# A change to a kernel

A Trainium2 kernel in raw Bass. Each change is traced through the code before it is run; then its result is given, and at the end why.

## The inputs

From the reference program:

~~~python
D_MODEL = 1024
BATCH = 1
SEQ = 128
DEPTH = 2
DEC_BATCH = 1
DEC_SEQ = 128
PAST_LEN = 128
GRID_W = 64
HEAD_DIM = 64
W_GROUP = D_MODEL // 4
H_GDN = W_GROUP // HEAD_DIM
H_RET = W_GROUP // HEAD_DIM
H_NAT = W_GROUP // HEAD_DIM
SC_WIDTH = W_GROUP
GDN_CONV = 3
SC_CONV = 3
CHUNK = 64
WIN_ROWS = 8
WIN_COLS = 16
QBLOCK = 128
ROPE_BASE = 10000.0
N_GROUPS = 4
EXPERTS_PER_GROUP = 8
N_EXPERTS = N_GROUPS * EXPERTS_PER_GROUP
TOP_K = 2
EXPERT_FF = 256
EPS = 1e-6
IN_SIZES = (3 * W_GROUP, W_GROUP, 2 * H_GDN, 2 * H_GDN, 3 * W_GROUP, W_GROUP, 3 * W_GROUP, 3 * SC_WIDTH)
IN_WIDTH = 3 * W_GROUP + W_GROUP + 4 * H_GDN + 4 * W_GROUP + 3 * W_GROUP + 3 * SC_WIDTH
kernel_name = 'hybrid_diffusion_parallel_heads_step'
~~~

The reference program's inputs, by name, type and shape:

~~~text
x_prompt: float32 [1, 128, 1024]
x_sample: float32 [1, 128, 1024]
state_gdn: float32 [1, 2, 2, 4, 64, 64]
state_ret: float32 [1, 2, 2, 4, 64, 64]
cache_nat_k: float32 [1, 2, 128, 4, 64]
cache_nat_v: float32 [1, 2, 128, 4, 64]
c: float32 [1, 1024]
c_ctx: float32 [1024]
ada_w: float32 [2, 1024, 6144]
ada_b: float32 [2, 6144]
norm_mix_w: float32 [2, 1024]
norm_ffn_w: float32 [2, 1024]
w_in: float32 [2, 1024, 3600]
gdn_conv_w: float32 [2, 3, 768]
gdn_a_log: float32 [2, 2, 4]
gdn_dt_bias: float32 [2, 2, 4]
gdn_norm_w: float32 [2, 64]
ret_gamma_logit: float32 [2, 2, 4]
nat_q_norm_w: float32 [2, 64]
nat_k_norm_w: float32 [2, 64]
nat_rpb: float32 [2, 4, 15, 31]
sc_conv_w: float32 [2, 3, 256]
w_out: float32 [2, 1024, 1024]
router_group_w: float32 [2, 1024, 4]
router_group_b: float32 [2, 4]
router_expert_w: float32 [2, 1024, 32]
router_expert_b: float32 [2, 32]
moe_w_gate: float32 [2, 32, 1024, 256]
moe_w_up: float32 [2, 32, 1024, 256]
moe_w_down: float32 [2, 32, 256, 1024]
~~~

## The kernel

This version passes the check below. Parts that the changes do not touch are left out, as marked.

~~~python
import math
from contextlib import ExitStack
import numpy as np
import concourse.bass as bass
from concourse import mybir
F32 = mybir.dt.float32
I32 = mybir.dt.int32
F32R = mybir.dt.float32r
ACT = mybir.ActivationFunctionType
ALU = mybir.AluOpType
AX = mybir.AxisListType
P = 128
D_MODEL, DEPTH = 1024, 2
KT = D_MODEL // P
NS = 2
TOK = NS * P
HEADS, HD = 4, 64
GRID_W, WIN_ROWS, WIN_COLS = 64, 8, 16
N_GROUPS, PER_GROUP, FF = 4, 8, 256
N_EXPERTS = N_GROUPS * PER_GROUP
QUAD, CAP = 4, 32
QUADS = N_EXPERTS // QUAD
GATE_UP, DOWN, DOWN_LAST = 0, 3, 2
PIECES = 2
PIECE_LANDINGS = {GATE_UP: 2 * QUADS, DOWN: QUADS, DOWN_LAST: 1}
ROUTER = N_GROUPS + N_EXPERTS
EPS = 1e-6
BIG = 1e30
QK_SCALE = HD ** -0.5
LEVELS = 7
RING, SLOT = 4, 6144
ADA_SLOTS, IN_SLOTS, OUT_SLOTS = 8, 5, 3
HEAD_SLOTS = ADA_SLOTS + IN_SLOTS + OUT_SLOTS
ADA_TILES = 6
ADA_FIRST = 3
ADA_UNITS = ADA_TILES * KT
def ada_piece(s, level):
    own = ADA_FIRST + (2 if s == 0 else 4)
    if level < 0:
        return own, 0, 2 * ADA_UNITS // 3
    if level == 0:
        return own, 2 * ADA_UNITS // 3, ADA_UNITS // 3
    if s == 0:
        return ADA_FIRST + 3, (level - 1) * (ADA_UNITS // 6), ADA_UNITS // 6
    return None, 0, 0
def inverse_count(s, level, g, transposed, lowest):
    per_group = 4 * (LEVELS - 1 - lowest) + 2
    if level == LEVELS - 1:
        return s * per_group + per_group - 1 + g
    return s * per_group + 4 * (level - lowest) + 2 * g + 1 + transposed
def slot_base(l, j):
    return l * (16 * HEAD_SLOTS // RING + 16 * PIECE_LANDINGS.get(j, 0))
def head_landed(l, n):
    return slot_base(l, n % RING) + 16 * (n // RING + 1)
def piece_landed(l, q, i):
    turns = {GATE_UP: 2 * (q + 1), DOWN: q + 1, DOWN_LAST: 1}[i]
    return slot_base(l, i) + 16 * HEAD_SLOTS // RING + 16 * turns
def ada_load(i):
    return i if i < ADA_FIRST else i + IN_SLOTS
def in_load(i):
    return ADA_FIRST + i
def out_load(i):
    return ADA_SLOTS + IN_SLOTS + i
TOKCOLS = 16 + 2 * HEADS * HD
OUT_TILES = (4, 2, 2)
assert HEAD_SLOTS % RING == 0 and QUAD * CAP == P and QUAD * SLOT == RING * SLOT
def layout(*parts):
    at, out = 0, {}
    for name, width in parts:
        out[name] = slice(at, at + width)
        at += width
    return out, at
CONST, CONST_W = layout(
# ... lines 74 to 77 left out
PARAM, PARAM_W = layout(
# ... lines 79 to 82 left out
ARENA, ARENA_W = layout(
# ... lines 84 to 86 left out
GROUP_W = 8 * 512
PER = dict(
# ... lines 89 to 102 left out
    ga_mm=16, ga_act=8, ga_dve=8, st_mm=8, st_act=8, silu=8, act_dve=8, tr_mm=8, act_t=8,
    d_mm=8, y_act=8, y_dve=8, sc_mm=8, piece_mm=PIECES * QUADS, y_mm=4,
)
def build_trunk(nc, src, dst):
    with ExitStack() as ctx:
        def sb(name, *shape):
            return ctx.enter_context(nc.sbuf_tensor(name, list(shape), F32))
        def two_types(name, *shape):
            with nc.sbuf_tensor(name, list(shape), F32) as plain:
                pass
            rounded = ctx.enter_context(nc.sbuf_tensor(name + "_r", list(shape), F32R))
            return plain, rounded
        with nc.sbuf_tensor("ring_all", [P, RING * SLOT], F32) as ring_all:
            pass
        ring, ring_r = zip(*(two_types(f"ring{j}", P, SLOT) for j in range(RING)))
        xT = sb("xT", P, KT, TOK)
        hT, hT_r = two_types("hT", P, KT, TOK)
# ... lines 120 to 146 left out
        most = ctx.enter_context(nc.sbuf_tensor("most", [P, 1], I32))
        ps = ctx.enter_context(nc.psum_tensor("ps", [P, 8, 512], F32))
        sem = {name: ctx.enter_context(nc.semaphore(name)) for name in PER}
        slot_in = [ctx.enter_context(nc.semaphore(f"slot_in{j}")) for j in range(RING)]
        const_in = ctx.enter_context(nc.semaphore("const_in"))
        cond_in = ctx.enter_context(nc.semaphore("cond_in"))
        cond_zero = ctx.enter_context(nc.semaphore("cond_zero"))
        cond_e = ctx.enter_context(nc.semaphore("cond_silu"))
        state_out = ctx.enter_context(nc.semaphore("state_out"))
        kv_out = ctx.enter_context(nc.semaphore("kv_out"))
        y_out = ctx.enter_context(nc.semaphore("y_out"))
        gen = {name: ctx.enter_context(nc.semaphore("gen_" + name))
               for name in ("go", "in", "gu", "silu", "act", "tr", "t")}
        chain_dve = ctx.enter_context(nc.semaphore("chain_dve"))
        chain_act = ctx.enter_context(nc.semaphore("chain_act"))
        def C(name):
            return const[:, CONST[name]]
        def Q(name):
            return param[:, PARAM[name]]
        def A(name):
            return arena[:, ARENA[name]]
        def bc(ap, *shape):
            return ap.broadcast_to([P, *shape])
# ... lines 170 to 186 left out
        def group(g, part):
            at = g0 + g * GROUP_W + part * 512
            return arena[:, at:at + 512].rearrange("p (h c) -> p h c", h=HEADS)
# ... lines 190 to 194 left out
        MOE, MOE_W = layout(
            ("norm2", 2048), ("ht", 2 * D_MODEL), ("sel", 2 * N_EXPERTS * CAP), ("selw", 2 * N_EXPERTS * CAP), ("xg", 2 * D_MODEL),
            ("sel_t", 2 * TOK), ("g_silu", FF), ("gat", FF), ("act_t", FF), ("ysb", D_MODEL),
            ("mask", 2 * N_EXPERTS), ("rank", 2 * N_EXPERTS), ("gen_t", 2 * TOK))
        assert MOE_W <= ARENA_W
        def M(name):
            return arena[:, MOE[name]]
        h_lo = hT_r[:]
        ph_hi, pw_hi = (arena_r[:, ARENA["gpad"]].rearrange("p (k t) -> p k t", k=KT),
                        [arena_r[:, at:at + 2048].rearrange("p (k n) -> p k n", k=KT) for at in (ARENA["norm"].start, ARENA["npad"].start)])
        ht = M("ht").rearrange("p (s n) -> p s n", s=2)
        sel, selw = (M(name).rearrange("p (s e c) -> p s e c", s=2, e=N_EXPERTS) for name in ("sel", "selw"))
        sel_cols, selw_cols = (M(name).rearrange("p (s n) -> p s n", s=2) for name in ("sel", "selw"))
        xg = M("xg").rearrange("p (b k c) -> p b k c", b=2, k=KT)
        sel_t = M("sel_t").rearrange("p (b t) -> p b t", b=2)
        g_silu, gat, act_t, ysb = M("g_silu"), M("gat"), M("act_t"), M("ysb")
        mask, rank = (M(name).rearrange("p (s e) -> p s e", s=2) for name in ("mask", "rank"))
        gen_t = M("gen_t").rearrange("p (k t) -> p k t", k=2)
        piece_at = {GATE_UP: slice(0, QUAD * 4096), DOWN: slice(QUAD * 4096, QUAD * SLOT)}
        def up_gate(e, k):
            slot = ring_all[:, piece_at[GATE_UP]].rearrange("p (e w k n) -> p e w k n", e=QUAD, w=2, k=KT)
            return slot[:, e, :, k, :]
        def down_rows(kk, e, half):
            slot = ring_all[:, piece_at[DOWN]].rearrange("p (e k h n) -> p e k h n", e=QUAD, k=2, h=2)
            return slot[:, e, kk, half, :]
        norm2 = arena[:, 0:2048]
        nat_s = norm[:, 0:1536]
        nat_t = A("raw")[:, 0:1536]
        ef = arena[:, ARENA["sb"].start:ARENA["sb"].start + 512].rearrange("p (h c) -> p h c", h=HEADS)
        eb = arena[:, ARENA["sb"].start + 512:ARENA["sb"].start + 1024].rearrange("p (h c) -> p h c", h=HEADS)
        qx = arena[:, ARENA["ub"].start:ARENA["ub"].start + 512].rearrange("p (d j c) -> p d j c", d=2, j=2)
        ret_a = norm[:, 0:1024].rearrange("p (s h c) -> p s h c", s=2, h=HEADS)
        ret_kd = norm[:, 1024:1536].rearrange("p (d n) -> p d n", d=2)
        upto = [C("upto_f"), C("upto_b")]
        after = [C("after_f"), C("after_b")]
        s_gdn = Q("s_gdn").rearrange("p (d j c) -> p d j c", d=2, j=2)
        s_ret = Q("s_ret").rearrange("p (d j c) -> p d j c", d=2, j=2)
        ck = Q("ck").rearrange("p (h c) -> p h c", h=HEADS)
        cv = Q("cv").rearrange("p (h c) -> p h c", h=HEADS)
        def bank(b, width=512):
            return ps[:, b, 0:width]
        def heads(ap):
            return ap.rearrange("p (h c) -> p h c", h=HEADS)
        def unit_slot(v):
            return 1 + v // 3, slice(v % 3 * 2 * P, (v % 3 + 1) * 2 * P)
        def tiles768(ap, cols):
            return ap.rearrange("p (k n) -> p k n", k=KT)[:, :, cols]
        def proj_bank(u):
            return (u + 2) % 8
        block = ctx.enter_context(nc.Block())
        def rise(layer, name, n):
            return layer * PER[name] + n
        class Links:
            def __init__(self):
                self.count = 0
            def next(self):
                self.count += 1
                return self.count
            def restart(self):
                self.count = 0
        @block.sync
        def _(sp):
            sp.dma_start(condT, src["condT"]).then_inc(cond_in, 16)
            def ring_in(n, what):
                rows, width = what
                sp.dma_start(ring[n % RING][:, 0:width], rows).then_inc(slot_in[n % RING], 16)
            loads = [None] * HEAD_SLOTS
            for i in range(ADA_SLOTS):
                loads[ada_load(i)] = ("ada_w", i, SLOT, "ada_mm", i + 1)
            for i in range(IN_SLOTS):
                loads[in_load(i)] = ("w_feat", i - 1, SLOT, "proj_mm", 3 * i + 3)
            loads[in_load(0)] = ("w_tok", None, KT * TOKCOLS, "proj_mm", 3)
            for i in range(OUT_SLOTS):
                loads[out_load(i)] = ("w_out", sum(OUT_TILES[:i]) * KT * P, OUT_TILES[i] * KT * P, "out_mm", i + 1)
            def head_slot(l, i):
                name, part, width, _, _ = loads[i]
                if name == "w_tok":
                    return src[name][l], width
                if name == "w_out":
                    return src[name][l][:, part:part + width], width
                return src[name][l, part], width
            def slot_free(l, i):
                if i < HEAD_SLOTS:
                    _, _, _, name, n = loads[i]
                    sp.wait_ge(sem[name], rise(l, name, n))
                else:
                    sp.wait_ge(sem["piece_mm"], rise(l, "piece_mm", i - HEAD_SLOTS + 1))
            gate_up_to = ring_all[:, piece_at[GATE_UP]].rearrange("p (e r) -> p e r", e=QUAD)
            down_to = ring_all[:, piece_at[DOWN]].rearrange("p (e r) -> p e r", e=QUAD)
            def gate_up_in(four, pair):
                e2 = slice(2 * pair, 2 * pair + 2)
                sp.dma_start(gate_up_to[:, e2, :], four[e2, :, 0:4096].rearrange("e p r -> p e r")).then_inc(slot_in[GATE_UP], 16)
            def down_in(four):
                sp.dma_start(down_to, four[:, :, 4096:SLOT].rearrange("e p r -> p e r")).then_inc(slot_in[DOWN], 16)
            def down_half_in(four, kk, piece):
                half = slice(kk * D_MODEL, (kk + 1) * D_MODEL)
                sp.dma_start(down_to[:, :, half], four[:, :, 4096:SLOT][:, :, half].rearrange("e p r -> p e r")).then_inc(slot_in[piece], 16)
            for l in range(DEPTH):
                for i in range(HEAD_SLOTS):
                    if i >= RING:
                        slot_free(l, i - RING)
                    elif l > 0:
                        slot_free(l - 1, HEAD_SLOTS + (QUADS - 1) * PIECES + int(piece_at[DOWN].start < (i + 1) * SLOT))
                    ring_in(i, head_slot(l, i))
                    if l == 0 and i == 0:
                        sp.dma_start(xT[:], src["xT"]).then_inc(const_in, 16)
                        sp.dma_start(const[:], src["const"]).then_inc(const_in, 16)
                    if i == RING - 1:
                        if l > 0:
                            sp.wait_ge(sem["layer_done"], l + 1)
                        sp.dma_start(param[:], src["param"][l]).then_inc(sem["param_dma"], 16)
                four = src["moe"][l, 0:QUAD]
                slot_free(l, HEAD_SLOTS - RING)
                slot_free(l, HEAD_SLOTS - RING + 1)
                gate_up_in(four, 0)
                slot_free(l, HEAD_SLOTS - RING + 2)
                gate_up_in(four, 1)
                slot_free(l, HEAD_SLOTS - RING + 3)
                down_in(four)
                for q in range(1, QUADS):
                    four = src["moe"][l, q * QUAD:(q + 1) * QUAD]
                    sp.wait_ge(sem["piece_mm"], rise(l, "piece_mm", PIECES * (q - 1) + 1))
                    gate_up_in(four, 0)
                    gate_up_in(four, 1)
                    sp.wait_ge(sem["piece_mm"], rise(l, "piece_mm", PIECES * q))
                    if q < QUADS - 1:
                        down_in(four)
                    else:
                        down_half_in(four, 0, DOWN)
                        down_half_in(four, 1, DOWN_LAST)
            sp.wait_ge(sem["layer_done"], DEPTH + 1)
            sp.dma_start(dst["yT"], xT[:]).then_inc(y_out, 16)
            sp.wait_ge(y_out, 16)
        @block.tensor
        def _(pe):
            mm = nc.tensor.matmul
            def in_slot(l, i):
                pe.wait_ge(slot_in[i % RING], head_landed(l, i))
            with pe.Fori(0, DEPTH) as l:
                pe.wait_ge(cond_e, 1)
                pe.wait_ge(sem["layer_done"], rise(l, "layer_done", 1))
                def ada(i, bank_in, units=range(ADA_UNITS)):
                    if units[0] == 0:
                        in_slot(l, ada_load(i))
                    slot = ring[ada_load(i) % RING][:]
                    for u in units:
                        m, k = divmod(u, KT)
                        lead = 2 * (ADA_TILES - 1 - m)
                        j = 32 * (k % 4)
                        last = mm(ps[j:j + 32, bank_in, 0:P], condp[:, k, lead:lead + 32], slot[:, k * 768 + m * P:k * 768 + (m + 1) * P],
                                  start=u < 4, stop=u >= ADA_UNITS - 4, tile_position=(0, j), skip_group_check=True)
                    if units[-1] == ADA_UNITS - 1:
                        last.then_inc(sem["ada_mm"], 1)
                def ada_transpose(i, bank_out):
                    pe.wait_ge(const_in, 32)
                    pe.wait_ge(sem["ada_row"], rise(l, "ada_row", i + 1))
                    mm(ps[:, bank_out, 0:2 * ADA_TILES], adarow[:], C("fold"),
                       start=True, stop=True).then_inc(sem["ada_tr"], 1)
                def norm_sum(squares, part, bank_in, tiles):
                    pe.wait_ge(sem["norm_sq"], rise(l, "norm_sq", part))
                    for k in tiles:
                        last = mm(bank(bank_in, TOK), C("ones"), squares[:, k * TOK:(k + 1) * TOK], start=k == 0, stop=k == KT - 1)
                    if tiles[-1] == KT - 1:
                        last.then_inc(sem["norm_mm"], 1)
# ... lines 359 to 371 left out
                pe.wait_ge(sem["h_dve"], rise(l, "h_dve", 1))
                slot = ring[in_load(0) % RING][:]
                in_slot(l, in_load(0))
                for s in range(NS):
                    for k in range(KT):
                        last = mm(bank(proj_bank(s)), hT[:, k, s * P:(s + 1) * P],
                                  slot[:, k * TOKCOLS + 16:(k + 1) * TOKCOLS], start=k == 0, stop=k == KT - 1)
                    last.then_inc(sem["proj_mm"], 1)
                for s in range(NS):
                    for k in range(KT):
                        last = mm(ps[:, proj_bank(2), 16 * s:16 * s + 16], hT[:, k, s * P:(s + 1) * P],
                                  slot[:, k * TOKCOLS:k * TOKCOLS + 16], start=k == 0, stop=k == KT - 1)
                last.then_inc(sem["proj_mm"], 1)
                free_of = {8: ("proj_dve", 1), 9: ("proj_dve", 2), 10: ("proj_dve", 3), 11: ("proj_act", 1),
# ... lines 386 to 478 left out
                def half_blocks(out, h, left, right):
                    for c in range(2):
                        part = slice(HD * c, HD * (c + 1))
                        last = mm(ps[part, out, h * P + HD * c:h * P + HD * (c + 1)], left[:, h, part], right[:, h, part],
                                  start=True, stop=True, tile_position=(0, HD * c), skip_group_check=True)
                    return last
                for s in range(NS):
# ... lines 486 to 592 left out
                    for j in range(2):
                        parts = [(group(g, 7)[:, 2 * j + i, :], group(g, 1)[:, 2 * j + i, :]) for g in range(2) for i in range(2)]
                        if s == 1:
                            parts += [(s_gdn[:, d, j, :], qdec[:, d, j, :]) for d in range(2)]
                        for n, (v, p) in enumerate(parts):
                            last = mm(ps[:, 6, j * P:(j + 1) * P], v, p, start=n == 0, stop=n == len(parts) - 1)
                    last.then_inc(sem["go_mm"], 1)
# ... lines 600 to 612 left out
                first = [sum(OUT_TILES[:i]) for i in range(OUT_SLOTS + 1)]
                for i, tiles in enumerate(OUT_TILES):
                    in_slot(l, out_load(i))
                    slot = ring[out_load(i) % RING][:]
                    for m in range(tiles):
                        f = first[i] + m
                        for k in range(KT):
                            at = (k * tiles + m) * P
                            last = mm(ps[:, f // 2, (f % 2) * TOK:(f % 2 + 1) * TOK], slot[:, at:at + P],
                                      hT[:, k, :], start=k == 0, stop=k == KT - 1)
                    last.then_inc(sem["out_mm"], 1)
# ... lines 624 to 634 left out
                for s in range(NS):
                    for half in range(2):
                        for k in range(4):
                            last = nc.tensor.transpose(ps[:, 2 + 2 * s + half, k * P:(k + 1) * P], hT[:, 4 * half + k, s * P:(s + 1) * P], ident)
                        last.then_inc(sem["ht_mm"], 1)
                pe.wait_ge(sem["route_oh"], rise(l, "route_oh", 1))
# ... lines 641 to 644 left out
                mm(ps[:, 1, 64:96], C("ones"), mask[:, 1], start=False, stop=True).then_inc(sem["rank_mm"], 1)
                def piece_here(q, i):
                    pe.wait_ge(slot_in[i], piece_landed(l, q, i))
                def gather(q):
                    pe.wait_ge(sem["sel"], rise(l, "sel", q // 2 + 1))
                    for half in range(2):
                        for k in range(4):
                            for s in range(NS):
                                at = (4 * half + k) * P
                                last = mm(ps[:, 5 + half, k * P:(k + 1) * P], ht[:, s, at:at + P], sel_cols[:, s, q * P:(q + 1) * P],
                                          start=s == 0, stop=s == 1)
                        last.then_inc(sem["ga_mm"], 1)
                def weights_turned(q):
                    pe.wait_ge(sem["selw"], rise(l, "selw", q // 2 + 1))
                    if q > 0:
                        pe.wait_ge(sem["st_act"], rise(l, "st_act", q))
                    for s in range(NS):
                        last = nc.tensor.transpose(ps[:, 7, TOK + s * P:TOK + (s + 1) * P], selw_cols[:, s, q * P:(q + 1) * P], ident)
                    last.then_inc(sem["st_mm"], 1)
                def gate_up(q):
                    pe.wait_ge(sem["ga_act"], rise(l, "ga_act", q + 1))
                    pe.wait_ge(sem["ga_dve"], rise(l, "ga_dve", q + 1))
                    piece_here(q, GATE_UP)
                    for k in range(KT):
                        for e in range(QUAD):
                            rows = slice(CAP * e, CAP * (e + 1))
                            last = mm(ps[rows, 4, :].rearrange("p (w n) -> p w n", w=2), xg[:, q % 2, k, rows], up_gate(e, k),
                                      start=k == 0, stop=k == KT - 1, tile_position=(0, CAP * e), skip_group_check=True)
                    last.then_inc(sem["piece_mm"], 1)
                def down(q):
                    for kk in range(2):
                        if kk == 0:
                            piece_here(q, DOWN)
                        elif q == QUADS - 1:
                            piece_here(q, DOWN_LAST)
                        for half in range(2):
                            for e in range(QUAD):
                                rows = slice(CAP * e, CAP * (e + 1))
                                last = mm(ps[rows, 5 + half, :], act_t[:, kk * P + CAP * e:kk * P + CAP * (e + 1)], down_rows(kk, e, half),
                                          start=kk == 0, stop=kk == 1, tile_position=(0, CAP * e), skip_group_check=True)
                            if kk == 1 and half == 0:
                                last.then_inc(sem["d_mm"], 1)
                    last.then_inc(sem["piece_mm"], 1)
                def scatter(q):
                    for f in range(KT):
# ... lines 690 to 694 left out
                        last = mm(ps[:, f // 2, (f % 2) * TOK:(f % 2 + 1) * TOK], ysb[:, f * P:(f + 1) * P], sel_t[:, q % 2, :],
                                  start=q == 0 and f % 2 == 0, stop=q == QUADS - 1, skip_group_check=True)
                        if q == QUADS - 1 and f % 2:
                            last.then_inc(sem["y_mm"], 1)
                    if q < QUADS - 1:
                        last.then_inc(sem["sc_mm"], 1)
                pe.wait_ge(const_in, 32)
                pe.wait_ge(sem["flag"], rise(l, "flag", 1))
                fullest = pe.value_load(most[0:1, 0:1], min_val=0, max_val=TOK)
                with pe.If(fullest < CAP + 1):
                    pe.wait_ge(sem["ht_act"], rise(l, "ht_act", 4))
                    gather(0)
                    weights_turned(0)
                    for q in range(QUADS):
                        gate_up(q)
                        if q < QUADS - 1:
                            gather(q + 1)
                            weights_turned(q + 1)
                        pe.wait_ge(sem["act_dve"], rise(l, "act_dve", q + 1))
                        pe.wait_ge(sem["st_act"], rise(l, "st_act", min(q + 2, QUADS)))
                        for kk in range(2):
                            last = nc.tensor.transpose(ps[:, 7, kk * P:(kk + 1) * P], gat[:, kk * P:(kk + 1) * P], ident)
                        last.then_inc(sem["tr_mm"], 1)
                        pe.wait_ge(sem["act_t"], rise(l, "act_t", q + 1))
                        if q < QUADS - 1:
                            pe.wait_ge(sem["ga_act"], rise(l, "ga_act", q + 2))
                            pe.wait_ge(sem["ga_dve"], rise(l, "ga_dve", q + 2))
                        down(q)
                        scatter(q)
                    pe.sem_inc(sem["sc_mm"], 1)
                with pe.Else():
                    pe.wait_ge(sem["ht_act"], rise(l, "ht_act", 4))
                    pe.wait_ge(sem["selw"], rise(l, "selw", 4))
                    for q in range(QUADS - 1):
                        for i in (GATE_UP, DOWN):
                            piece_here(q, i)
                            pe.sem_inc(sem["piece_mm"], 1)
                    for i in (GATE_UP, DOWN, DOWN_LAST):
                        piece_here(QUADS - 1, i)
                    pe.sem_inc(gen["go"], 1)
                    for b in range(4):
                        mm(bank(b), C("zeros"), const[:, 0:512], start=True, stop=True, skip_group_check=True)
                    w_gu = ring[0][:, 0:4096].rearrange("p (w k n) -> p k w n", w=2, k=KT)
                    w_d = ring[0][:, 4096:6144].rearrange("p (k n) -> p k n", k=2)
                    with pe.Fori(0, N_EXPERTS) as e:
                        pe.wait_ge(gen["in"], 16)
                        pe.sem_clear(gen["in"])
                        for s in range(NS):
                            for k in range(KT):
                                last = mm(bank(4 + s).rearrange("p (w n) -> p w n", w=2), hT[:, k, s * P:(s + 1) * P], w_gu[:, k],
# ... lines 745 to 747 left out
                        for s in range(NS):
                            for kk in range(2):
                                last = nc.tensor.transpose(ps[:, 7, kk * TOK + s * P:kk * TOK + (s + 1) * P],
                                                           xg[:, s, kk, :], ident)
                        last.then_inc(gen["tr"], 1)
                        pe.wait_ge(gen["t"], e + 1)
                        for f in range(KT):
                            for kk in range(2):
                                last = mm(ps[:, f // 2, (f % 2) * TOK:(f % 2 + 1) * TOK], w_d[:, kk, f * P:(f + 1) * P], gen_t[:, kk, :],
                                          start=False, stop=True, skip_group_check=True)
                        last.then_inc(gen["go"], 1)
                    pe.wait_ge(gen["go"], N_EXPERTS + 1)
                    for name in gen:
                        pe.sem_clear(gen[name])
                    pe.sem_inc(sem["piece_mm"], PIECES)
                    for name in ("ga_mm", "st_mm", "tr_mm", "d_mm", "sc_mm", "y_mm"):
                        pe.sem_inc(sem[name], PER[name])
        @block.scalar
        def _(act):
# ... lines 767 to 771 left out
            with act.Fori(0, DEPTH) as l:
# ... lines 773 to 775 left out
                def square_sums():
                    at = 0
                    for i, tiles in enumerate(OUT_TILES):
                        act.wait_ge(sem["res_dve"], rise(l, "res_dve", i + 1))
                        go(norm2[:, at * TOK:(at + tiles) * TOK], xT[:, at:at + tiles, :].rearrange("p k t -> p (k t)"),
                           ACT.Square).then_inc(sem["norm_sq"], 1)
                        at += tiles
                def inverse_rms(n):
                    act.wait_ge(sem["norm_mm"], rise(l, "norm_mm", n))
                    go(rstd[:], bank(1 if n == 1 else 5, TOK), ACT.Ln, bias=EPS, scale=1.0 / D_MODEL).then_inc(chain_act, 1)
                    act.wait_ge(chain_act, links.next())
                    go(rstd[:], rstd[:], ACT.Exp, scale=-0.5).then_inc(sem["norm_rs"], 1)
                def modulate(n):
                    act.wait_ge(sem["h_scaled"], rise(l, "h_scaled", n + 1))
                    which, sh = (0, 0) if n == 1 else (1, 24)
                    for k in range(4):
                        for s in range(NS):
                            t = hT[:, k, s * P:(s + 1) * P]
                            last = go(t, t, ACT.Identity, bias=adaT[:, sh + k, s:s + 1], scale=scale1[:, which, k, s:s + 1])
                    last.then_inc(sem["h_act"], 1)
                def ada_rows(i, bank_in):
                    act.wait_ge(sem["ada_mm"], rise(l, "ada_mm", i + 1))
                    if i > 0:
                        act.wait_ge(sem["ada_tr"], rise(l, "ada_tr", i))
                    go(adarow[:], ps[:, bank_in, 0:P], ACT.Copy).then_inc(sem["ada_row"], 1)
# ... lines 801 to 808 left out
                def unit_high(v):
                    i, cols = unit_slot(v)
                    if v % 3 == 0:
                        n = in_load(i)
                        act.wait_ge(slot_in[n % RING], head_landed(l, n))
                    if v > 1:
                        act.wait_ge(sem["proj_mm"], rise(l, "proj_mm", v + 2))
                    go(pw_hi[v % 2], tiles768(ring[in_load(i) % RING][:], cols), ACT.Copy).then_inc(sem["p_hi"], 1)
                def copy_unit(u, out, how=ACT.Copy):
                    act.wait_ge(sem["proj_mm"], rise(l, "proj_mm", u + 1))
                    go(out, bank(proj_bank(u)), how).then_inc(sem["proj_act"], 1)
# ... lines 820 to 898 left out
                for s in range(NS):
# ... lines 900 to 913 left out
                    for b in range(1, LEVELS):
                        for g in range(2):
                            act.wait_ge(sem["inv_dmm"], rise(l, "inv_dmm", (s * LEVELS + b) * 2 + g + 1))
                            go(group(g, 5).rearrange("p h c -> p (h c)"), bank(2 + g), ACT.Copy).then_inc(sem["inv_dev"], 1)
                        if s == 0 and b == LEVELS - 1:
                            ada_rows(ADA_FIRST + 3, 6)
                act.wait_ge(sem["go_dve"], rise(l, "go_dve", 2))
# ... lines 921 to 938 left out
                links.restart()
                def gathered(q):
                    act.wait_ge(sem["ga_mm"], rise(l, "ga_mm", 2 * q + 1))
                    go(xg[:, q % 2, 0:4, :].rearrange("p k c -> p (k c)"), bank(5), ACT.Copy).then_inc(sem["ga_act"], 1)
                    act.wait_ge(sem["st_mm"], rise(l, "st_mm", q + 1))
                    go(sel_t[:, q % 2, :], ps[:, 7, TOK:2 * TOK], ACT.Copy).then_inc(sem["st_act"], 1)
                act.wait_ge(const_in, 32)
                act.wait_ge(sem["flag"], rise(l, "flag", 1))
                fullest = act.value_load(most[0:1, 0:1], min_val=0, max_val=TOK)
                with act.If(fullest < CAP + 1):
                    gathered(0)
                    for q in range(QUADS):
                        act.wait_ge(sem["piece_mm"], rise(l, "piece_mm", PIECES * q + 1))
                        go(g_silu, bank(4, FF), ACT.Silu).then_inc(sem["silu"], 1)
                        if q < QUADS - 1:
                            gathered(q + 1)
                        act.wait_ge(sem["d_mm"], rise(l, "d_mm", q + 1))
                        if q > 0:
                            act.wait_ge(sem["sc_mm"], rise(l, "sc_mm", q))
                        go(ysb[:, 0:512], bank(5), ACT.Copy).then_inc(sem["y_act"], 1)
                with act.Else():
                    with act.Fori(0, N_EXPERTS) as e:
                        act.wait_ge(gen["go"], e + 1)
                        act.dma_start(ring[0][:], src["moe"].rearrange("l e p n -> (l e) p n")[bass.ds(l * N_EXPERTS + e, 1)].rearrange("o p n -> (o p) n"))\
                           .then_inc(gen["in"], 16)
                        for s in range(NS):
                            act.wait_ge(gen["gu"], e * 2 + (s + 1))
                            go(xg[:, s, 2:4, :].rearrange("p k c -> p (k c)"), bank(4 + s, FF), ACT.Silu).then_inc(gen["silu"], 1)
                    for name in ("ga_act", "st_act", "silu", "y_act"):
                        act.sem_inc(sem[name], PER[name])
        @block.vector
        def _(dve):
            V = nc.vector
# ... lines 972 to 974 left out
            with dve.Fori(0, DEPTH) as l:
# ... lines 976 to 981 left out
                def ada_columns(i, bank_out):
                    dve.wait_ge(sem["ada_tr"], rise(l, "ada_tr", i + 1))
                    m = slice(ADA_TILES * i, ADA_TILES * (i + 1))
                    tt(adaT[:, m, :], ps[:, bank_out, 0:2 * ADA_TILES].rearrange("p (m s) -> p m s", s=NS),
                       bc(Q("ada_b")[:, m].unsqueeze(2), ADA_TILES, NS), ALU.add).then_inc(sem["ada_dve"], 1)
                def norm_scale(n, at, name):
                    return stt(scale1[:, n], adaT[:, at:at + KT, :], 1.0, bc(Q(name).unsqueeze(2), KT, NS), ALU.add, ALU.mult)
                def modulate(n):
                    dve.wait_ge(sem["norm_rs"], rise(l, "norm_rs", n))
                    if n == 1:
# ... lines 992 to 995 left out
                        norm_scale(0, 8, "norm_mix").then_inc(sem["h_scaled"], 1)
                    else:
                        for half in range(2):
                            k4 = slice(4 * half, 4 * half + 4)
                            tt(hT[:, k4, :], xT[:, k4, :], bc(rstd[:].unsqueeze(1), 4, TOK), ALU.mult).then_inc(sem["h_scaled"], 1)
                    dve.wait_ge(sem["h_scaled"], rise(l, "h_scaled", 2 * n))
                    which, sh = (0, 0) if n == 1 else (1, 24)
                    for k in range(4, KT):
                        for s in range(NS):
# ... lines 1005 to 1025 left out
                def unit_low(v):
                    dve.wait_ge(sem["p_hi"], rise(l, "p_hi", v + 1))
                    i, cols = unit_slot(v)
                    tt(tiles768(ring_r[in_load(i) % RING][:], cols), tiles768(ring[in_load(i) % RING][:], cols), pw_hi[v % 2],
                       ALU.subtract).then_inc(sem["p_lo"], 1)
                def conv_tap(tap, out, inp, taps, tiles):
                    for m in range(tiles):
                        k = taps[:, 3 * m + tap:3 * m + tap + 1]
                        t = inp[:, m, :, tap:tap + P]
                        o = out(m)
                        last = ts(o, t, k, None, ALU.mult) if tap == 0 else stt(o, t, k, o, ALU.mult, ALU.add)
                    return last
# ... lines 1038 to 1136 left out
                def states(out, first):
                    for i in range(2):
                        lo = slice(64 * i, 64 * i + 64)
                        last = copy(out[lo], ps[lo, first:first + 2, :].rearrange("p d (j n) -> p d j n", j=2)[:, :, :, 192 * i:192 * i + HD])
                    return last
# ... lines 1142 to 1232 left out
                def residual(gate, tiles):
                    for f in tiles:
                        for s in range(NS):
                            t = xT[:, f, s * P:(s + 1) * P]
                            last = stt(t, ps[:, f // 2, (f % 2) * TOK + s * P:(f % 2) * TOK + (s + 1) * P],
                                       adaT[:, gate + f, s:s + 1], t, ALU.mult, ALU.add)
                    return last
# ... lines 1240 to 1270 left out
                dve.wait_ge(chain_dve, links.next())
                for n, (m, oh) in enumerate(((m1, oh1), (m2, oh2))):
                    V.tensor_reduce(m, els, AX.X, ALU.max).then_inc(chain_dve, 1)
                    dve.wait_ge(chain_dve, links.next())
# ... lines 1275 to 1282 left out
                    if n == 0:
                        stt(els, oh1, -BIG, els, ALU.mult, ALU.add).then_inc(chain_dve, 1)
                        dve.wait_ge(chain_dve, links.next())
                tt(e2, m2, m1, ALU.subtract).then_inc(sem["route_d2"], 1)
                tt(c8, oh1, oh2, ALU.add).then_inc(chain_dve, 1)
                dve.wait_ge(chain_dve, links.next())
# ... lines 1289 to 1295 left out
                dve.wait_ge(sem["route_exp2"], rise(l, "route_exp2", 1))
                ts(tw, e2, 1.0, None, ALU.add).then_inc(chain_dve, 1)
                dve.wait_ge(chain_dve, links.next())
                V.reciprocal(tw, tw).then_inc(chain_dve, 1)
                dve.wait_ge(chain_dve, links.next())
                tt(tw, tw, gw, ALU.mult).then_inc(chain_dve, 1)
                dve.wait_ge(chain_dve, links.next())
                tt(e2, e2, tw, ALU.mult).then_inc(chain_dve, 1)
                dve.wait_ge(chain_dve, links.next())
                tt(oh1, oh1, bc(tw.unsqueeze(2), 2, PER_GROUP), ALU.mult)
                tt(oh2, oh2, bc(e2.unsqueeze(2), 2, PER_GROUP), ALU.mult).then_inc(chain_dve, 1)
                dve.wait_ge(chain_dve, links.next())
                tt(c8, oh1, oh2, ALU.add).then_inc(chain_dve, 1)
# ... lines 1309 to 1317 left out
                for g in range(N_GROUPS):
                    eight = slice(g * PER_GROUP, (g + 1) * PER_GROUP)
                    if g == N_GROUPS - 1:
                        dve.wait_ge(sem["flag"], rise(l, "flag", 1))
                    tt(sel[:, :, eight, :], bc(C("cross_f")[:, 0:CAP].unsqueeze(1).unsqueeze(1), 2, PER_GROUP, CAP),
                       bc(rank[:, :, eight].unsqueeze(3), 2, PER_GROUP, CAP), ALU.is_equal).then_inc(sem["sel"], 1)
                def gathered(q):
                    dve.wait_ge(sem["ga_mm"], rise(l, "ga_mm", 2 * q + 2))
                    copy(xg[:, q % 2, 4:8, :].rearrange("p k c -> p (k c)"), bank(6)).then_inc(sem["ga_dve"], 1)
                fullest = dve.value_load(most[0:1, 0:1], min_val=0, max_val=TOK)
                with dve.If(fullest < CAP + 1):
                    gathered(0)
                    for q in range(QUADS):
                        dve.wait_ge(sem["silu"], rise(l, "silu", q + 1))
                        tt(gat, ps[:, 4, FF:2 * FF], g_silu, ALU.mult).then_inc(sem["act_dve"], 1)
                        if q < QUADS - 1:
                            gathered(q + 1)
                        dve.wait_ge(sem["tr_mm"], rise(l, "tr_mm", q + 1))
                        copy(act_t, bank(7, FF)).then_inc(sem["act_t"], 1)
                        dve.wait_ge(sem["piece_mm"], rise(l, "piece_mm", PIECES * (q + 1)))
                        if q > 0:
                            dve.wait_ge(sem["sc_mm"], rise(l, "sc_mm", q))
                        copy(ysb[:, 512:1024], bank(6)).then_inc(sem["y_dve"], 1)
                with dve.Else():
                    with dve.Fori(0, N_EXPERTS) as e:
                        for s in range(NS):
                            dve.wait_ge(gen["silu"], e * 2 + (s + 1))
                            stt(xg[:, s, 0:2, :].rearrange("p k c -> p (k c)"), ps[:, 4 + s, FF:2 * FF], comb_flat[:, bass.ds(e + s * N_EXPERTS, 1)],
                                xg[:, s, 2:4, :].rearrange("p k c -> p (k c)"), ALU.mult, ALU.mult).then_inc(gen["act"], 1)
                        dve.wait_ge(gen["tr"], e + 1)
                        copy(gen_t.rearrange("p k t -> p (k t)"), bank(7)).then_inc(gen["t"], 1)
# ... lines 1349 to 1355 left out
        def _(pool):
            G = nc.gpsimd
# ... lines 1358 to 1427 left out
def constants():
# ... lines 1429 to 1431 left out
    def put(name, a):
        c[:, CONST[name]] = a
# ... lines 1434 to 1441 left out
    half = HD // 4
# ... lines 1443 to 1455 left out
    put("colmask", np.tile(np.where(inside, 0.0, -BIG), (P // GRID_W, 1)))
# ... lines 1457 to 1466 left out
def kernel(x_prompt, x_sample, state_gdn, state_ret, cache_nat_k, cache_nat_v, c, c_ctx,
# ... lines 1468 to 1473 left out
    A = np.asarray
    def feat(a):
        a = A(a)
        return np.swapaxes(a.reshape(*a.shape[:-1], -1, P), -1, -2)
    def rows(a):
        a = A(a)
        return np.moveaxis(a.reshape(*a.shape[:-2], -1, P, a.shape[-1]), -3, -2)
# ... lines 1481 to 1497 left out
    moe = np.concatenate([rows(moe_w_gate).reshape(DEPTH, N_EXPERTS, P, -1), rows(moe_w_up).reshape(DEPTH, N_EXPERTS, P, -1),
                          rows(moe_w_down).reshape(DEPTH, N_EXPERTS, P, -1)], -1)
    par = np.zeros((DEPTH, P, PARAM_W), np.float32)
    def put(name, a):
        par[:, :, PARAM[name]] = a
    def everywhere(a):
        return np.broadcast_to(A(a).reshape(DEPTH, 1, -1), (DEPTH, P, A(a)[0].size))
    def pair(a):
        return np.concatenate([A(a), A(a)], 1)[:, :, None]
    put("norm_mix", feat(norm_mix_w))
# ... lines 1508 to 1544 left out
    src = {n: nc.dram_tensor(f"in_{n}", list(a.shape), F32, kind="ExternalInput").ap() for n, a in arrays.items()}
    outs = dict(yT=(P, KT, TOK), nkT=(DEPTH, P, 2, P), nv=(DEPTH, P, 2, 2, HD), s_ret=(DEPTH, P, 4 * HD), s_gdn=(DEPTH, P, 4 * HD))
    dst = {n: nc.dram_tensor(f"out_{n}", list(shape), F32, kind="ExternalOutput").ap() for n, shape in outs.items()}
# ... lines 1548 to 1550 left out
    def state(a):
        return np.asarray(a).reshape(DEPTH, 2, HD, 2, 2, HD).transpose(0, 3, 4, 1, 2, 5).reshape(1, DEPTH, 2, HEADS, HD, HD)
# ... lines 1553 to 1557 left out
~~~

## The check

Each version is built for the chip and then run in the instruction-level simulator with its race detector on. The run must end, and the outputs must be finite and agree with the reference within bounds. A version can fail by a data race, a semaphore race, a deadlock, NaN or inf, wrong values, a read of memory that it has not written, or a refusal by the build. The simulator fills memory that was never written with NaN and refuses most reads of bytes that still belong to an earlier tile.

## Change 1, to the kernel above

~~~diff
--- before.py
+++ after.py
@@ -20,9 +20,10 @@
 N_EXPERTS = N_GROUPS * PER_GROUP
 QUAD, CAP = 4, 32
 QUADS = N_EXPERTS // QUAD
-GATE_UP, DOWN, DOWN_LAST = 0, 3, 2
-PIECES = 2
-PIECE_LANDINGS = {GATE_UP: 2 * QUADS, DOWN: QUADS, DOWN_LAST: 1}
+GATE, UP, DOWN, DOWN_LAST = 0, 1, 3, 2
+PIECES = 3
+PIECE_LANDINGS = {GATE: QUADS, UP: QUADS, DOWN: QUADS, DOWN_LAST: 1}
+PIECE_W = QUAD * 2048
 ROUTER = N_GROUPS + N_EXPERTS
 EPS = 1e-6
 BIG = 1e30
@@ -49,11 +50,11 @@
         return s * per_group + per_group - 1 + g
     return s * per_group + 4 * (level - lowest) + 2 * g + 1 + transposed
 def slot_base(l, j):
-    return l * (16 * HEAD_SLOTS // RING + 16 * PIECE_LANDINGS.get(j, 0))
+    return l * (16 * HEAD_SLOTS // RING + 16 * PIECE_LANDINGS[j])
 def head_landed(l, n):
     return slot_base(l, n % RING) + 16 * (n // RING + 1)
 def piece_landed(l, q, i):
-    turns = {GATE_UP: 2 * (q + 1), DOWN: q + 1, DOWN_LAST: 1}[i]
+    turns = 1 if i == DOWN_LAST else q + 1
     return slot_base(l, i) + 16 * HEAD_SLOTS // RING + 16 * turns
 def ada_load(i):
     return i if i < ADA_FIRST else i + IN_SLOTS
@@ -210,13 +211,11 @@
         g_silu, gat, act_t, ysb = M("g_silu"), M("gat"), M("act_t"), M("ysb")
         mask, rank = (M(name).rearrange("p (s e) -> p s e", s=2) for name in ("mask", "rank"))
         gen_t = M("gen_t").rearrange("p (k t) -> p k t", k=2)
-        piece_at = {GATE_UP: slice(0, QUAD * 4096), DOWN: slice(QUAD * 4096, QUAD * SLOT)}
-        def up_gate(e, k):
-            slot = ring_all[:, piece_at[GATE_UP]].rearrange("p (e w k n) -> p e w k n", e=QUAD, w=2, k=KT)
-            return slot[:, e, :, k, :]
+        piece = [ring_all[:, i * PIECE_W:(i + 1) * PIECE_W].rearrange("p (e r) -> p e r", e=QUAD) for i in range(PIECES)]
+        def gate_rows(w, e, k):
+            return piece[w][:, e, k * FF:(k + 1) * FF]
         def down_rows(kk, e, half):
-            slot = ring_all[:, piece_at[DOWN]].rearrange("p (e k h n) -> p e k h n", e=QUAD, k=2, h=2)
-            return slot[:, e, kk, half, :]
+            return piece[2][:, e, kk * D_MODEL + half * 512:kk * D_MODEL + (half + 1) * 512]
         norm2 = arena[:, 0:2048]
         nat_s = norm[:, 0:1536]
         nat_t = A("raw")[:, 0:1536]
@@ -279,22 +278,17 @@
                     sp.wait_ge(sem[name], rise(l, name, n))
                 else:
                     sp.wait_ge(sem["piece_mm"], rise(l, "piece_mm", i - HEAD_SLOTS + 1))
-            gate_up_to = ring_all[:, piece_at[GATE_UP]].rearrange("p (e r) -> p e r", e=QUAD)
-            down_to = ring_all[:, piece_at[DOWN]].rearrange("p (e r) -> p e r", e=QUAD)
-            def gate_up_in(four, pair):
-                e2 = slice(2 * pair, 2 * pair + 2)
-                sp.dma_start(gate_up_to[:, e2, :], four[e2, :, 0:4096].rearrange("e p r -> p e r")).then_inc(slot_in[GATE_UP], 16)
-            def down_in(four):
-                sp.dma_start(down_to, four[:, :, 4096:SLOT].rearrange("e p r -> p e r")).then_inc(slot_in[DOWN], 16)
-            def down_half_in(four, kk, piece):
+            def piece_in(i, four, landed):
+                sp.dma_start(piece[i], four[:, :, i * 2048:(i + 1) * 2048].rearrange("e p r -> p e r")).then_inc(slot_in[landed], 16)
+            def down_half_in(kk, four, landed):
                 half = slice(kk * D_MODEL, (kk + 1) * D_MODEL)
-                sp.dma_start(down_to[:, :, half], four[:, :, 4096:SLOT][:, :, half].rearrange("e p r -> p e r")).then_inc(slot_in[piece], 16)
+                sp.dma_start(piece[2][:, :, half], four[:, :, 4096:SLOT][:, :, half].rearrange("e p r -> p e r")).then_inc(slot_in[landed], 16)
             for l in range(DEPTH):
                 for i in range(HEAD_SLOTS):
                     if i >= RING:
                         slot_free(l, i - RING)
                     elif l > 0:
-                        slot_free(l - 1, HEAD_SLOTS + (QUADS - 1) * PIECES + int(piece_at[DOWN].start < (i + 1) * SLOT))
+                        slot_free(l - 1, HEAD_SLOTS + (QUADS - 1) * PIECES + min(((i + 1) * SLOT - 1) // PIECE_W, PIECES - 1))
                     ring_in(i, head_slot(l, i))
                     if l == 0 and i == 0:
                         sp.dma_start(xT[:], src["xT"]).then_inc(const_in, 16)
@@ -303,25 +297,19 @@
                         if l > 0:
                             sp.wait_ge(sem["layer_done"], l + 1)
                         sp.dma_start(param[:], src["param"][l]).then_inc(sem["param_dma"], 16)
-                four = src["moe"][l, 0:QUAD]
-                slot_free(l, HEAD_SLOTS - RING)
-                slot_free(l, HEAD_SLOTS - RING + 1)
-                gate_up_in(four, 0)
-                slot_free(l, HEAD_SLOTS - RING + 2)
-                gate_up_in(four, 1)
-                slot_free(l, HEAD_SLOTS - RING + 3)
-                down_in(four)
-                for q in range(1, QUADS):
+                for q in range(QUADS):
                     four = src["moe"][l, q * QUAD:(q + 1) * QUAD]
-                    sp.wait_ge(sem["piece_mm"], rise(l, "piece_mm", PIECES * (q - 1) + 1))
-                    gate_up_in(four, 0)
-                    gate_up_in(four, 1)
-                    sp.wait_ge(sem["piece_mm"], rise(l, "piece_mm", PIECES * q))
-                    if q < QUADS - 1:
-                        down_in(four)
-                    else:
-                        down_half_in(four, 0, DOWN)
-                        down_half_in(four, 1, DOWN_LAST)
+                    for i, landed in enumerate((GATE, UP, DOWN)):
+                        if q == 0:
+                            for j in range(i * PIECE_W // SLOT, ((i + 1) * PIECE_W - 1) // SLOT + 1):
+                                slot_free(l, HEAD_SLOTS - RING + j)
+                        else:
+                            sp.wait_ge(sem["piece_mm"], rise(l, "piece_mm", PIECES * (q - 1) + i + 1))
+                        if q == QUADS - 1 and landed == DOWN:
+                            down_half_in(0, four, DOWN)
+                            down_half_in(1, four, DOWN_LAST)
+                        else:
+                            piece_in(i, four, landed)
             sp.wait_ge(sem["layer_done"], DEPTH + 1)
             sp.dma_start(dst["yT"], xT[:]).then_inc(y_out, 16)
             sp.wait_ge(y_out, 16)
@@ -664,13 +652,14 @@
                 def gate_up(q):
                     pe.wait_ge(sem["ga_act"], rise(l, "ga_act", q + 1))
                     pe.wait_ge(sem["ga_dve"], rise(l, "ga_dve", q + 1))
-                    piece_here(q, GATE_UP)
-                    for k in range(KT):
-                        for e in range(QUAD):
-                            rows = slice(CAP * e, CAP * (e + 1))
-                            last = mm(ps[rows, 4, :].rearrange("p (w n) -> p w n", w=2), xg[:, q % 2, k, rows], up_gate(e, k),
-                                      start=k == 0, stop=k == KT - 1, tile_position=(0, CAP * e), skip_group_check=True)
-                    last.then_inc(sem["piece_mm"], 1)
+                    for w, landed in enumerate((GATE, UP)):
+                        piece_here(q, landed)
+                        for k in range(KT):
+                            for e in range(QUAD):
+                                rows = slice(CAP * e, CAP * (e + 1))
+                                last = mm(ps[rows, 4, w * FF:(w + 1) * FF], xg[:, q % 2, k, rows], gate_rows(w, e, k),
+                                          start=k == 0, stop=k == KT - 1, tile_position=(0, CAP * e), skip_group_check=True)
+                        last.then_inc(sem["piece_mm"], 1)
                 def down(q):
                     for kk in range(2):
                         if kk == 0:
@@ -726,10 +715,10 @@
                     pe.wait_ge(sem["ht_act"], rise(l, "ht_act", 4))
                     pe.wait_ge(sem["selw"], rise(l, "selw", 4))
                     for q in range(QUADS - 1):
-                        for i in (GATE_UP, DOWN):
+                        for i in (GATE, UP, DOWN):
                             piece_here(q, i)
                             pe.sem_inc(sem["piece_mm"], 1)
-                    for i in (GATE_UP, DOWN, DOWN_LAST):
+                    for i in (GATE, UP, DOWN, DOWN_LAST):
                         piece_here(QUADS - 1, i)
                     pe.sem_inc(gen["go"], 1)
                     for b in range(4):
@@ -1329,6 +1318,7 @@
                     gathered(0)
                     for q in range(QUADS):
                         dve.wait_ge(sem["silu"], rise(l, "silu", q + 1))
+                        dve.wait_ge(sem["piece_mm"], rise(l, "piece_mm", PIECES * q + 2))
                         tt(gat, ps[:, 4, FF:2 * FF], g_silu, ALU.mult).then_inc(sem["act_dve"], 1)
                         if q < QUADS - 1:
                             gathered(q + 1)
~~~

### Trace

1. The hunks, in the diff's order.
 - Constants: `GATE, UP, DOWN, DOWN_LAST = 0, 1, 3, 2`, `PIECES` goes from 2 to 3, `PIECE_W` is 8192, and landings are 8, 8, 8, 1.
 - `slot_base` and `piece_landed`: new semaphore arithmetic.
 - Views: `piece[0..2]` over `ring_all`, with `gate_rows` and `down_rows`.
 - Sync queue: one DMA each for gate, up and down, split only for the last down. Layer-crossing waits use `PIECE_W`.
 - Tensor `gate_up`: gate loop into bank 4 columns 0:256, then up loop into 256:512, with an increment after each.
 - Tensor Else branch: three pieces per quad.
 - Vector: an added wait on `piece_mm` at `PIECES * q + 2`.

2. Do the ring pieces match the data? An expert row in `moe` is gate 2048, up 2048, down 2048. `piece_in(i, ...)` takes columns `i * 2048:(i + 1) * 2048` of four experts into `piece[i]`, 4*2048 = 8192 columns. `gate_rows(w, e, k)` reads `k * 256` onward, and KT*FF = 2048. `down_rows` reads `kk * 1024 + half * 512`, the old `(k h n)` order. Three pieces of 8192 make 24576 = RING*SLOT. The views agree and stay in bounds. Each matmul output is 32 partitions by 256 fp32, inside one bank, and `tile_position` matches its start partition.

3. Does a first piece overwrite a head slot still in use? For q=0 the range is `i * PIECE_W // SLOT` to `((i + 1) * PIECE_W - 1) // SLOT`. For i=0: 0 to 8191//6144 = 1. For i=1: 1 to 16383//6144 = 2. For i=2: 2 to 3. So `slot_free` covers loads 12,13, then 13,14, then 14,15, which are the ring slots overlapped. No byte is left uncovered.

4. Later quads. `piece_mm` in the If branch goes 3q+1 (gate), 3q+2 (up), 3q+3 (down). The load of piece i for q waits `PIECES * (q - 1) + i + 1`: q=1 waits 1, 2, 3; q=4 waits 10, 11, 12; q=7 waits 19, 20, 21. Each is the increment on the last matmul that reads the piece, and matmuls complete in program order.

5. Into layer 1: `min(((i + 1) * SLOT - 1) // PIECE_W, PIECES - 1)` gives 0, 1, 2, 2 for i = 0..3. `slot_free(0, 37 + c)` waits `piece_mm` at 22+c, so 22, 23, 24, 24. Load 1 spans 6144..12287, pieces 0 and 1, and 23 covers both. Load 2 spans 12288..18431, pieces 1 and 2, and 24 covers both. `PER["piece_mm"]` is 3*8 = 24, equal to the layer's increments.

6. Landing semaphores. Head loads give 4*16 = 64 per ring semaphore. GATE at q=0, l=0 is `0 + 64 + 16` = 80; q=7 gives 192, and `slot_base(1, 0)` is 64+128 = 192. UP on `slot_in[1]` has the same numbers. DOWN on `slot_in[3]` has 8 landings, ending at 192. DOWN_LAST on `slot_in[2]` has one: 80, and base 64+16 = 80. Could two DMAs be in flight on one of these? UP q=0 is issued after load 13 was consumed, and UP q=1 after `piece_mm` 2, following the tensor engine's own wait for UP q=0. The last down halves land on different semaphores. Each target is met only by its own full sixteen.

7. Else branch: seven quads times three increments make 21, `piece_here` covers all four last landings, and `pe.sem_inc(sem["piece_mm"], PIECES)` brings 24 after the expert loop. The sync queue's last pieces need 19, 20, 21, which are available. The next layer's load 0 needs 22, so it cannot enter `ring[0]` before the loop ends. No stall appears.

8. Bank 4 in the If branch. The scalar engine runs `act.wait_ge(sem["piece_mm"], rise(l, "piece_mm", PIECES * q + 1))` and then `go(g_silu, bank(4, FF), ACT.Silu)`. Before the change `PIECES * q + 1` counted the last matmul of gate and up together. Now it counts the last gate matmul only. At q=0, l=0 the wait is for 1.

9. What does the tensor engine do after that increment? It enters w=1: `piece_here(0, UP)` waits `slot_in[1]` at 80, a DMA landing, then 8*4 = 32 matmuls write `ps[rows, 4, 256:512]`. Is there a wait on `silu` in that stretch? The printed body of `gate_up` has none, and the UP DMA at q=0 depends only on head loads 13 and 14, not on the silu. At q=3 the gate increment is 10, the scalar read waits for 10, and the up matmuls wait for `slot_in[1]` at 128, whose DMA waits `piece_mm` 8. At q=7 the values are 22 and 192. In every trip the scalar read of columns 0:256 and the tensor writes of 256:512 have no edge between them.

10. Are disjoint columns enough? The Trainium skill's PSUM page says no: TensorE writing and ScalarE reading one bank and 32-partition quadrant at once is a collision, disjoint columns included, with an error raised and readers mostly getting wrong data. The silu reads all 128 partitions and the four column groups write all four quadrants, so the quadrant exception gives no escape. The 2 KiB stride of `ps` puts both halves in bank 4.

11. Does `start=k == 0` of the up group harm the finished gate sums? The clear takes bits over the bank, not data, and the gate group has had its k=7 matmul. The up columns overwrite at k=0 and accumulate afterwards. Values alone would be right.

12. The vector read of `ps[:, 4, FF:2 * FF]` has both `silu` and `PIECES * q + 2`. The up matmuls are done and the silu read is over, so this reader meets neither engine. Next trip's gate writes follow `act_dve` at q+1, which the tensor engine awaits before `down(q)`. Only the silu is exposed.

13. Does the surrounding code keep engines apart by bank? The tensor engine waits `st_act` at `min(q + 2, QUADS)` before transposing into bank 7 columns 0:256, while the scalar engine reads columns 256:512. By bytes that wait has no overlap to guard; by bank it does. `d_mm` after half 0 releases bank 5 alone. The split of bank 4 departs from that.

14. Left-out lines: parts of constants, kernel, modulate and scatter cannot be traced; none sits between the gate and up loops.

15. Weighing: ring coverage, counts and layer crossing hold. The one fault is the silu read of bank 4 against the up matmuls, open at every quad from q=0 of layer 0 when the If branch runs. It should be reported as a PSUM bank conflict before any value comparison. The remaining doubt is whether the detector judges by bank or by bytes.

Verdict before the run: it fails with a data race (chance of passing: 22 in 100).

### Result

The version failed with a data race.

~~~text
PsumBankConflict: PSUM bank conflict (core 0): Activation READ(ps) and the earlier PE WRITE(ps) both use PSUM bank 4, partitions 0-31, and nothing orders them: the earlier instruction is PE instruction #1846 and engine Activation is only synchronized with PE instructions through #1837.
Prior Instruction I-2627 :  PE Matmult out=[dt.float32@ps_set+2304:[[4096, 32], [1, 256]]] in=[dt.float32@ring_all_set+8704:[[24576, 128], [1, 256]], dt.float32@arena_set+8448:[[16416, 128], [1, 32]]] start_tensor_calc=False stop_tensor_calc=False tile_size=(128, 32) tile_position=(0, 0) 
Current Instruction I-4132 : ACT Activation wait:S[piece_mm]>=R[Activation_tmp_4129] out=[dt.float32@arena_set+10752:[[16416, 128], [1, 256]]] in=[dt.float32@ps_set+2048:[[4096, 128], [1, 256]], 0, 1, 0] func=ActivationFunctionType.Silu  update:S[silu]++1
~~~

## Trying a fix

Steps 8 to 10 found this fault. The `Activation READ(ps)` is the silu of `bank(4, FF)`, synchronized only through PE #1837; the unordered PE #1846 is an up matmul at `ps_set+2304`, column 256 of bank 4. The silu must wait for the up increment, `PIECES * q + 2`.

~~~diff
--- before.py
+++ after.py
@@ -938,5 +938,5 @@
                     gathered(0)
                     for q in range(QUADS):
-                        act.wait_ge(sem["piece_mm"], rise(l, "piece_mm", PIECES * q + 1))
+                        act.wait_ge(sem["piece_mm"], rise(l, "piece_mm", PIECES * q + 2))
                         go(g_silu, bank(4, FF), ACT.Silu).then_inc(sem["silu"], 1)
                         if q < QUADS - 1:
~~~

The up increment sits on the last matmul into bank 4, so the silu starts after both groups. The next gate group still waits for `act_dve`, which follows `silu`. No deadlock arises, because the gate and up loops wait only for `ga_act`, `ga_dve` and their landings. Three separate pieces and their loads stay, and every per-layer count is unchanged. The remaining risk is a left-out line that still assumes two pieces, or a fault hidden behind this one. Chance of passing: 91 in 100.

The patched version passed the check.

The run confirms that waiting for `PIECES * q + 2` removes the conflict and that no second fault shows in the check; the patched version was not run on a chip. The patch cures the fault and keeps the three pieces and their loads. It gives up the overlap of the Silu with the up matmuls of the same quad. The added vector wait at that count is now implied by `silu`.

## Why change 1 failed

The deciding rule is the Trainium skill's PSUM page's: keep engines apart by bank and 32-partition quadrant, not by address. Before the change, `PIECES * q + 1` rose on the last matmul of gate and up together, so the Silu's wait covered every write of the quad to the bank. A chip would be harmed where the accesses overlap: the page measured `PSUM_COLLISION` and wrong reads even for disjoint columns. Not run on a chip here.

The trace in hindsight. Steps 8 to 10 decided it. The conflict report settles step 15's doubt: the detector judges by bank and partitions.

Step 9 is false in "depends only on head loads 13 and 14": the sync queue also passes load 12's wait, for the gate piece, first. The Silu is still absent from that chain.

Step 13 holds for the bytes of bank 7. The same `st_act` wait also orders the write of `sel_t` before `scatter` reads it. For `scatter(7)` it is not the only printed order: the count of 8 is already awaited at q=6, and at q=7 the wait for `act_dve` 8 follows `silu` 8, which ACT issues after that write.

The counts of steps 3 to 7 recount correctly. The patched version passed, so no second fault showed.

To carry over. When one matmul phase in a PSUM bank is split into two with an increment after each, recompute every wait on that semaphore. A reader on another engine must not overlap any matmul into a bank and quadrant that it reads, even if its own columns are finished. Either it waits for the last of those matmuls, or the later ones wait for it.
